# Rescheduling the mLSTM gate scan on the vector engine and the store of its running-maximum row

A Trainium2 kernel in raw Bass, reviewed for correctness before it was run.

## The reference

~~~python
import jax, jax.numpy as jnp
from jax import lax
import numpy as np
D_MODEL = 2048
BATCH = 1
SEQ = 256
DEPTH = 2
MEM_LEN = 256
HEAD_DIM = 128
RET_HEADS = 4
RET_WIDTH = RET_HEADS * HEAD_DIM
RET_CHUNK = 128
MLA_HEADS = 4
MLA_NOPE = 128
MLA_ROPE = 64
MLA_V = 128
MLA_Q_RANK = 384
MLA_KV_RANK = 128
MLA_WIDTH = MLA_HEADS * MLA_V
ATTN_BLOCK = 128
MLSTM_HEADS = 4
MLSTM_WIDTH = MLSTM_HEADS * HEAD_DIM
MLSTM_CHUNK = 128
CONV_WIDTH = 4
MEM_HEADS = 4
MEM_WIDTH = MEM_HEADS * HEAD_DIM
MIX_WIDTH = RET_WIDTH + MLA_WIDTH + MLSTM_WIDTH + MEM_WIDTH
ROPE_THETA = 10000.0
LN_EPS = 1e-5
RMS_EPS = 1e-6
DEEPNORM_ALPHA = (2 * DEPTH) ** 0.25
DEEPNORM_BETA = (8 * DEPTH) ** -0.25
IN_SPLITS = (RET_WIDTH, RET_WIDTH, RET_WIDTH,
             MLA_Q_RANK, MLA_KV_RANK, MLA_ROPE,
             MLSTM_WIDTH, MLSTM_WIDTH, MLSTM_WIDTH,
             MLSTM_HEADS, MLSTM_HEADS,
             MEM_WIDTH,
             MIX_WIDTH)
IN_WIDTH = sum(IN_SPLITS)
kernel_name = "hymba_ret_mla_mlstm_deepnorm"
def _split_cols(h, sizes):
    idx = np.cumsum(sizes)[:-1].tolist()
    return jnp.split(h, idx, axis=-1)
def _heads(t, n):
    b, s, _ = t.shape
    return t.reshape(b, s, n, -1).transpose(0, 2, 1, 3)
def _merge(t):
    b, n, s, d = t.shape
    return t.transpose(0, 2, 1, 3).reshape(b, s, n * d)
def _to_chunks(t, size):
    b, h, s = t.shape[:3]
    t = t.reshape(b, h, s // size, size, *t.shape[3:])
    return jnp.moveaxis(t, 2, 0)
def _from_chunks(t):
    n, b, h, size = t.shape[:4]
    return jnp.moveaxis(t, 0, 2).reshape(b, h, n * size, *t.shape[4:])
def _layernorm(x, g, b):
    xf = x.astype(jnp.float32)
    mu = xf.mean(-1, keepdims=True)
    var = jnp.mean(jnp.square(xf - mu), -1, keepdims=True)
    y = (xf - mu) * lax.rsqrt(var + LN_EPS) * g.astype(jnp.float32) + b.astype(jnp.float32)
    return y.astype(x.dtype)
def _rmsnorm(x, g):
    xf = x.astype(jnp.float32)
    y = xf * lax.rsqrt(jnp.mean(jnp.square(xf), -1, keepdims=True) + RMS_EPS) * g.astype(jnp.float32)
    return y.astype(x.dtype)
def _head_norm(h, g):
    n, d = h.shape[1], h.shape[3]
    mu = h.mean(-1, keepdims=True)
    var = jnp.mean(jnp.square(h - mu), -1, keepdims=True)
    return (h - mu) * lax.rsqrt(var + LN_EPS) * g.astype(jnp.float32).reshape(n, 1, d)
def _rope(t, positions):
    half = t.shape[-1] // 2
    freqs = ROPE_THETA ** (-jnp.arange(half, dtype=jnp.float32) / half)
    ang = positions.astype(jnp.float32)[:, None, :, None] * freqs
    cos, sin = jnp.cos(ang), jnp.sin(ang)
    tf = t.astype(jnp.float32)
    t1, t2 = tf[..., :half], tf[..., half:]
    return jnp.concatenate([t1 * cos - t2 * sin, t2 * cos + t1 * sin], -1).astype(t.dtype)
def _retention(q, k, v, positions):
    b, n, s, d = q.shape
    q = _rope(q, positions)
    k = _rope(k, positions) * d ** -0.5
    log_g = jnp.log1p(-jnp.exp2(-5.0 - jnp.arange(n, dtype=jnp.float32)))
    size = RET_CHUNK
    idx = jnp.arange(size, dtype=jnp.float32)
    rel = idx[:, None] - idx[None, :]
    decay_in = jnp.where(rel >= 0, jnp.exp(log_g[:, None, None] * jnp.maximum(rel, 0.0)), 0.0)
    decay_q = jnp.exp(log_g[:, None] * (idx + 1.0))[..., None]
    decay_k = jnp.exp(log_g[:, None] * (size - 1.0 - idx))[..., None]
    decay_chunk = jnp.exp(log_g * size)[:, None, None]
    def step(state, inp):
        qc, kc, vc = inp
        sc = jnp.einsum('bhqd,bhkd->bhqk', qc, kc) * decay_in
        out = jnp.einsum('bhqk,bhkd->bhqd', sc, vc) + jnp.einsum('bhqd,bhde->bhqe', qc, state) * decay_q
        state = decay_chunk * state + jnp.einsum('bhkd,bhke->bhde', kc * decay_k, vc)
        return state, out
    state0 = jnp.zeros((b, n, d, v.shape[-1]), jnp.float32)
    _, out = lax.scan(step, state0, (_to_chunks(q, size), _to_chunks(k, size), _to_chunks(v, size)))
    return _from_chunks(out)
def _causal_attention(q, k, v):
    b, n, s, d = q.shape
    nb = s // ATTN_BLOCK
    qb = jnp.moveaxis(q.reshape(b, n, nb, ATTN_BLOCK, d), 2, 0)
    kpos = jnp.arange(s)
    def one_block(args):
        qblk, bi = args
        sc = jnp.einsum('bhqd,bhkd->bhqk', qblk, k).astype(jnp.float32)
        qpos = bi * ATTN_BLOCK + jnp.arange(ATTN_BLOCK)
        sc = jnp.where(kpos[None, :] <= qpos[:, None], sc, -jnp.inf)
        p = jax.nn.softmax(sc, axis=-1).astype(v.dtype)
        return jnp.einsum('bhqk,bhkd->bhqd', p, v)
    out = lax.map(one_block, (qb, jnp.arange(nb)))
    return _from_chunks(out)
def _mla(c_q, c_kv, k_pe, q_norm_g, w_uq, kv_norm_g, w_ukv, positions):
    b, s, _ = c_q.shape
    q = (_rmsnorm(c_q, q_norm_g) @ w_uq).reshape(b, s, MLA_HEADS, MLA_NOPE + MLA_ROPE).transpose(0, 2, 1, 3)
    q = jnp.concatenate([q[..., :MLA_NOPE], _rope(q[..., MLA_NOPE:], positions)], -1)
    kv = (_rmsnorm(c_kv, kv_norm_g) @ w_ukv).reshape(b, s, MLA_HEADS, MLA_NOPE + MLA_V).transpose(0, 2, 1, 3)
    k_rot = _rope(k_pe[:, None], positions)
    k = jnp.concatenate([kv[..., :MLA_NOPE], jnp.broadcast_to(k_rot, (b, MLA_HEADS, s, MLA_ROPE))], -1)
    v = kv[..., MLA_NOPE:]
    return _causal_attention(q * (MLA_NOPE + MLA_ROPE) ** -0.5, k, v)
def _causal_conv(t, w, bias):
    kw, c = w.shape
    tp = jnp.pad(t, ((0, 0), (kw - 1, 0), (0, 0)))
    y = lax.conv_general_dilated(tp, w[:, None, :], window_strides=(1,), padding='VALID',
                                 dimension_numbers=('NWC', 'WIO', 'NWC'), feature_group_count=c)
    return y + bias
def _mlstm(q, k, v, i_pre, f_pre):
    b, n, s, d = q.shape
    size = MLSTM_CHUNK
    k = k * d ** -0.5
    log_f = jax.nn.log_sigmoid(f_pre)
    causal = jnp.tril(jnp.ones((size, size), bool))
    def step(carry, inp):
        c_st, n_st, m_st = carry
        qc, kc, vc, ic, fc = inp
        cum = jnp.cumsum(fc, -1)
        log_d = jnp.where(causal, cum[..., :, None] - cum[..., None, :] + ic[..., None, :], -jnp.inf)
        inter = cum + m_st[..., None]
        m_t = jnp.maximum(inter, log_d.max(-1))
        sc = jnp.einsum('bhqd,bhkd->bhqk', qc, kc) * jnp.exp(log_d - m_t[..., None])
        w_inter = jnp.exp(inter - m_t)
        num = jnp.einsum('bhqk,bhkd->bhqd', sc, vc) + w_inter[..., None] * jnp.einsum('bhqd,bhde->bhqe', qc, c_st)
        den = sc.sum(-1) + w_inter * jnp.einsum('bhqd,bhd->bhq', qc, n_st)
        h = num / jnp.maximum(jnp.abs(den), jnp.exp(-m_t))[..., None]
        cum_last = cum[..., -1]
        log_wk = cum_last[..., None] - cum + ic
        m_new = jnp.maximum(cum_last + m_st, log_wk.max(-1))
        wk = jnp.exp(log_wk - m_new[..., None])
        decay = jnp.exp(cum_last + m_st - m_new)
        c_st = decay[..., None, None] * c_st + jnp.einsum('bhkd,bhke->bhde', kc * wk[..., None], vc)
        n_st = decay[..., None] * n_st + jnp.einsum('bhkd,bhk->bhd', kc, wk)
        return (c_st, n_st, m_new), h
    carry0 = (jnp.zeros((b, n, d, v.shape[-1]), jnp.float32), jnp.zeros((b, n, d), jnp.float32),
              jnp.zeros((b, n), jnp.float32))
    _, h = lax.scan(step, carry0, (_to_chunks(q, size), _to_chunks(k, size), _to_chunks(v, size),
                                   _to_chunks(i_pre, size), _to_chunks(log_f, size)))
    return _from_chunks(h)
def _mem_attention(q, mem, w_mem_kv):
    k, v = jnp.split(mem @ w_mem_kv, 2, axis=-1)
    qh = _heads(q, MEM_HEADS) * HEAD_DIM ** -0.5
    kh, vh = _heads(k, MEM_HEADS), _heads(v, MEM_HEADS)
    sc = jnp.einsum('bhqd,bhkd->bhqk', qh, kh).astype(jnp.float32)
    p = jax.nn.softmax(sc, axis=-1).astype(vh.dtype)
    return jnp.einsum('bhqk,bhkd->bhqd', p, vh)
def _layer(x, mem, positions, w_in, ret_norm_g, mla_q_norm_g, mla_w_uq, mla_kv_norm_g, mla_w_ukv,
           ml_conv_w, ml_conv_b, ml_w_q, ml_w_k, ml_i_bias, ml_f_bias, ml_skip, ml_norm_g,
           w_mem_kv, w_out, ln_g, ln_b):
    f32 = jnp.float32
    b, s, _ = x.shape
    (r_q, r_k, r_v, a_cq, a_ckv, a_kpe, l_x, l_v, l_o, l_i, l_f, c_q, z) = _split_cols(x @ w_in, IN_SPLITS)
    ret = _retention(_heads(r_q, RET_HEADS).astype(f32), _heads(r_k, RET_HEADS).astype(f32),
                     _heads(r_v, RET_HEADS).astype(f32), positions)
    ret = _merge(_head_norm(ret, ret_norm_g))
    mla = _merge(_mla(a_cq, a_ckv, a_kpe, mla_q_norm_g, mla_w_uq, mla_kv_norm_g, mla_w_ukv,
                      positions)).astype(f32)
    xc = jax.nn.silu(_causal_conv(l_x, ml_conv_w, ml_conv_b))
    xc_h = xc.reshape(b, s, MLSTM_HEADS, HEAD_DIM)
    lq = jnp.einsum('bshd,hde->bhse', xc_h, ml_w_q).astype(f32)
    lk = jnp.einsum('bshd,hde->bhse', xc_h, ml_w_k).astype(f32)
    lv = _heads(l_v, MLSTM_HEADS).astype(f32)
    i_pre = jnp.swapaxes(l_i + ml_i_bias, 1, 2).astype(f32)
    f_pre = jnp.swapaxes(l_f + ml_f_bias, 1, 2).astype(f32)
    cell = _mlstm(lq, lk, lv, i_pre, f_pre) * jax.nn.sigmoid(_heads(l_o, MLSTM_HEADS).astype(f32))
    mls = _merge(_head_norm(cell, ml_norm_g)) + ml_skip.astype(f32) * xc.astype(f32)
    memo = _merge(_mem_attention(c_q, mem, w_mem_kv)).astype(f32)
    y = jnp.concatenate([ret, mla, mls, memo], axis=-1) * jax.nn.silu(z.astype(f32))
    y = y.astype(x.dtype) @ w_out
    return _layernorm(DEEPNORM_ALPHA * x + y, ln_g, ln_b)
def setup_inputs(seed: int = 0) -> dict:
    key = jax.random.key(seed)
    ks = jax.random.split(key, 24)
    f32 = jnp.float32
    def nrm(k, shape, std):
        return jax.random.normal(k, shape, f32) * std
    def gain(k, shape):
        return 1.0 + 0.02 * jax.random.normal(k, shape, f32)
    L = DEPTH
    return {
        "x": nrm(ks[0], (BATCH, SEQ, D_MODEL), 1.0),
        "mem": nrm(ks[1], (BATCH, MEM_LEN, D_MODEL), 1.0),
        "positions": jnp.tile(jnp.arange(SEQ, dtype=jnp.int32)[None, :], (BATCH, 1)),
        "w_in": nrm(ks[2], (L, D_MODEL, IN_WIDTH), D_MODEL ** -0.5),
        "ret_norm_g": gain(ks[3], (L, RET_WIDTH)),
        "mla_q_norm_g": gain(ks[4], (L, MLA_Q_RANK)),
        "mla_w_uq": nrm(ks[5], (L, MLA_Q_RANK, MLA_HEADS * (MLA_NOPE + MLA_ROPE)), MLA_Q_RANK ** -0.5),
        "mla_kv_norm_g": gain(ks[6], (L, MLA_KV_RANK)),
        "mla_w_ukv": nrm(ks[7], (L, MLA_KV_RANK, MLA_HEADS * (MLA_NOPE + MLA_V)), MLA_KV_RANK ** -0.5),
        "ml_conv_w": nrm(ks[8], (L, CONV_WIDTH, MLSTM_WIDTH), CONV_WIDTH ** -0.5),
        "ml_conv_b": nrm(ks[9], (L, MLSTM_WIDTH), 0.02),
        "ml_w_q": nrm(ks[10], (L, MLSTM_HEADS, HEAD_DIM, HEAD_DIM), HEAD_DIM ** -0.5),
        "ml_w_k": nrm(ks[11], (L, MLSTM_HEADS, HEAD_DIM, HEAD_DIM), HEAD_DIM ** -0.5),
        "ml_i_bias": nrm(ks[12], (L, MLSTM_HEADS), 0.1),
        "ml_f_bias": jnp.linspace(3.0, 6.0, MLSTM_HEADS, dtype=f32)[None, :] + nrm(ks[13], (L, MLSTM_HEADS), 0.1),
        "ml_skip": gain(ks[14], (L, MLSTM_WIDTH)),
        "ml_norm_g": gain(ks[15], (L, MLSTM_WIDTH)),
        "w_mem_kv": nrm(ks[16], (L, D_MODEL, 2 * MEM_WIDTH), D_MODEL ** -0.5),
        "w_out": nrm(ks[17], (L, MIX_WIDTH, D_MODEL), DEEPNORM_BETA * MIX_WIDTH ** -0.5),
        "ln_g": gain(ks[18], (L, D_MODEL)),
        "ln_b": nrm(ks[19], (L, D_MODEL), 0.02),
    }
def reference(x, mem, positions, w_in, ret_norm_g, mla_q_norm_g, mla_w_uq, mla_kv_norm_g, mla_w_ukv,
              ml_conv_w, ml_conv_b, ml_w_q, ml_w_k, ml_i_bias, ml_f_bias, ml_skip, ml_norm_g,
              w_mem_kv, w_out, ln_g, ln_b):
    for l in range(DEPTH):
        x = _layer(x, mem, positions, w_in[l], ret_norm_g[l], mla_q_norm_g[l], mla_w_uq[l],
                   mla_kv_norm_g[l], mla_w_ukv[l], ml_conv_w[l], ml_conv_b[l], ml_w_q[l], ml_w_k[l],
                   ml_i_bias[l], ml_f_bias[l], ml_skip[l], ml_norm_g[l], w_mem_kv[l], w_out[l],
                   ln_g[l], ln_b[l])
    return x
_drawn_inputs = setup_inputs
def setup_inputs(seed=0):
    import zlib
    import numpy as np
    out = dict(_drawn_inputs(seed))
    spreads = {}
    factors = {'mem': 3.695,
     'ret_norm_g': 8.0,
     'mla_q_norm_g': 8.0,
     'mla_kv_norm_g': 8.0,
     'ml_conv_b': 8.0,
     'ml_i_bias': 64.0,
     'ml_skip': 23.343,
     'ml_norm_g': 8.0,
     'w_mem_kv': 3.553}
    for name, (base, spread) in spreads.items():
        noise = np.random.default_rng([zlib.crc32(name.encode()), seed]).standard_normal(out[name].shape)
        drawn = base * np.exp(spread * noise) if base else spread * noise
        out[name] = __import__('jax').numpy.asarray(drawn.astype(out[name].dtype))
    for name, factor in factors.items():
        out[name] = (out[name] * factor).astype(out[name].dtype)
    return out
~~~

## The kernel before

This version passed the check below.

Parts that the change does not touch are left out, as marked.

~~~python
from contextlib import ExitStack
import numpy as np
import concourse.bass as bass
from concourse import mybir
F32 = mybir.dt.float32
F32R = mybir.dt.float32r
I32 = mybir.dt.int32
ALU = mybir.AluOpType
ACT = mybir.ActivationFunctionType
AX = mybir.AxisListType
P = 128
DEPTH = 2
D_MODEL = 2048
SEQ = 256
MEM_LEN = 256
HEADS = 4
HD = 128
NOPE, ROT = 128, 64
QRANK, KVRANK = 384, 128
TAPS = 4
NT = SEQ // P
KT = D_MODEL // P
GROUPS = 4
W = HEADS * HD
THETA = 10000.0
LN_EPS, RMS_EPS = 1e-5, 1e-6
ALPHA = (2 * DEPTH) ** 0.25
MLA_SCALE = float(NOPE + ROT) ** -0.5
HEAD_SCALE = float(HD) ** -0.5
PAD = TAPS - 1
TRI = 3 * P
MASKED = 1e30
_sizes = (W, W, W, QRANK, KVRANK, ROT, W, W, W, HEADS, HEADS, W, GROUPS * W)
_names = ("rq", "rk", "rv", "aq", "akv", "ape", "lx", "lv", "lo", "li", "lf", "cq", "z")
COL = dict(zip(_names, np.concatenate([[0], np.cumsum(_sizes)[:-1]]).tolist()))
AKV_W = 256
SMALL = AKV_W - KVRANK
C_GATE, C_CQ = ROT, ROT + 2 * HEADS
QHEAD = SMALL - C_CQ
FEAT = W // 2
def _halves(*names):
    return [(f"{n}{q}", FEAT, "feat") for n in names for q in range(2)]
CHUNKS = [("memv", W, "tok"), ("memk", W, "tok"), *_halves("lx", "cq"),
          ("akv", AKV_W, "tok"), ("aq", QRANK - QHEAD, "tok"), ("lv", W, "tok"), ("lo", W, "tok"),
          ("rq", W, "tok"), ("rk", W, "tok"), ("rv", W, "tok"),
          ("z0", W, "tok"), ("z3", W, "tok"), ("z2", W, "tok"), *_halves("z1_"),
          ("out0", 512, "tok"), ("out1", 512, "tok"), ("out2", 512, "tok"),
          ("out3", 256, "tok"), ("out4", 256, "tok")]
NCH = len(CHUNKS)
CI = {c[0]: i for i, c in enumerate(CHUNKS)}
OUT0 = CI["out0"]
OUTCOL = [0, 512, 1024, 1536, 1792]
NOUT = len(OUTCOL)
OUT_ORDER = [12, 13, 14, 15, 0, 1, 2, 3, 8, 9, 10, 11, 4, 5, 6, 7]
SPAN = [KT // 2 if layout == "feat" else KT for _, _, layout in CHUNKS]
WIDTH = [2 * w if layout == "feat" else w for _, w, layout in CHUNKS]
SLOT_AT = np.concatenate([[0], np.cumsum(SPAN)]).tolist()
LAST = NCH - 1
WIDE_OUT = LAST - 1
PLACE = [(c, k) for c in range(LAST) for k in range(SPAN[c])]
SLOTS = len(PLACE)
def width(l, c):
    return 2 * WIDTH[c] if l < DEPTH - 1 and c == WIDE_OUT else WIDTH[c]
PAIRS = SLOTS // 2
RAW = 4
RING = 5
AHEAD = 4
CHUNK_AT = np.concatenate([[0], np.cumsum([n * P * w for n, w in zip(SPAN, WIDTH)])]).tolist()
C_RETG, C_CG, C_CONVW, C_CONVB, C_SKIP, C_MLG, C_IB, C_FB = 0, 4, 8, 24, 28, 32, 36, 37
C_LNG, C_LNB = 38, 38 + KT
NCOLS = 38 + 2 * KT
K_DECAY = 0
K_TRI = K_DECAY + HEADS * TRI
K_BIG = K_TRI + TRI
NCONST = K_BIG + TRI
FR, FM = HD // 2, ROT // 2
PE_AT = {}
FIRST_PE, FIRST_ACT, FIRST_DVE = {}, {}, {}
LATER_PE, LATER_ACT, LATER_DVE = {}, {}, {}
def _put(table, slot, *step):
    table.setdefault(slot, []).append(step)
for _j in range(8):
    _put(LATER_PE, 16 + 2 * _j, "xT", _j)
for _h in range(HEADS):
    _put(PE_AT, (71, 75, 81, 87)[_h], "mem_scores", _h)
    _put(PE_AT, 153 + 6 * _h, "mla_scores", _h)
for _s, *_step in [
        (106, "mem_out", 0), (113, "mem_out", 1),
        (72, "ml_fold", 0), (89, "ml_q", 0), (89, "ml_q", 1),
        (91, "gateT", 0), (105, "gate_cols", 0),
        (112, "ml_scores", 0), (112, "ml_scores", 1), (121, "ml_scores", 2), (121, "ml_scores", 3),
        (121, "ml_out", 0), (121, "ml_out", 1), (129, "ml_out", 2), (129, "ml_out", 3),
        (132, "mla_qr", 0), (132, "mla_qr", 1), (135, "mla_kn", 0), (135, "mla_kn", 1),
        (138, "mla_qn", 0), (138, "mla_qn", 1), (142, "mla_v", 0), (142, "mla_v", 1),
        (184, "mla_out", 0), (196, "mla_out", 1),
        (190, "ret_scores", 0), (190, "ret_scores", 1), (200, "ret_scores", 2), (200, "ret_scores", 3),
        (197, "ret_out", 0), (207, "ret_out", 1)]:
    _put(PE_AT, _s, *_step)
NBANK = 4
ACT_AT = {}
for _j in range(8):
    _put(LATER_ACT, 8 + 3 * _j // 2, "normalise", _j)
    _put(LATER_ACT, 21 + 2 * _j, "x_hi", _j)
    _put(FIRST_ACT, 15 + 2 * _j, "x_hi", _j)
    if _j:
        _put(FIRST_ACT, 2 * _j - 1, "m_hi", _j + 1)
_put(FIRST_ACT, 0, "m_hi", 1)
_put(FIRST_ACT, 44, "rotary", 0)
for _h in range(HEADS):
    _put(ACT_AT, (78, 82, 88, 94)[_h], "mem_exp", _h)
    _put(ACT_AT, (102, 103, 110, 111)[_h], "mem_pT", _h)
    _put(ACT_AT, 160 + 6 * _h, "mla_exp", _h)
for _s, *_step in [
        (44, "part", "lx", 0), (52, "part", "lx", 1),
        (60, "part", "cq", 0), (68, "part", "cq", 1),
        (236, "part", "z1_", 0), (244, "part", "z1_", 1),
        (53, "memk", 0), (55, "memk", 1),
        (65, "silu_conv", 0), (66, "silu_conv", 1), (62, "cq", 0), (70, "cq", 1), (84, "akv", 0), (85, "akv", 1),
        (77, "ml_fold", 0), (93, "ml_q", 0), (94, "ml_q", 1),
        (97, "softplus", 0), (100, "gate_floor", 0), (100, "aq", 0), (101, "aq", 1),
        (114, "ml_decay", 0), (115, "ml_decay", 1), (119, "ml_decay", 2), (120, "ml_decay", 3),
        (116, "lv", 0), (117, "lv", 1), (122, "wukv", 0), (124, "wukv", 1), (126, "ckvT", 0), (132, "lo", 0), (133, "lo", 1),
        (138, "mla_kn", 0), (140, "mla_kn", 1), (141, "mla_qn", 0), (143, "mla_qn", 1),
        (145, "mla_v", 0), (147, "mla_v", 1), (150, "qrT", 0), (151, "kpeT", 0),
        (180, "rv", 0), (181, "rv", 1), (184, "rkT", 0), (186, "rkT", 1),
        (196, "silu", 0, 0), (197, "silu", 0, 1), (227, "silu", 3, 0), (228, "silu", 3, 1),
        (240, "silu", 2, 0), (241, "silu", 2, 1), (241, "silu", 1, 0), (246, "silu", 1, 1),
        (231, "y_hi", 0), (232, "y_hi", 1), (234, "y_hi", 2), (236, "y_hi", 3),
        (245, "y_hi", 4), (246, "y_hi", 5), (251, "y_hi", 6), (252, "y_hi", 7)]:
    _put(ACT_AT, _s, *_step)
DVE_AT = {}
for _j in range(8):
    _put(LATER_DVE, 21 + 2 * _j, "x_lo", _j)
    _put(FIRST_DVE, 16 + 2 * _j, "x_lo", _j)
    _put(FIRST_DVE, 22 + 2 * _j, "angles", _j)
    if _j > 2:
        _put(FIRST_DVE, 2 * _j - 1, "m_lo", _j + 1)
    _put(DVE_AT, (49, 50, 51, 52, 55, 57, 59, 60)[_j], "conv", _j)
    _put(LATER_DVE, 248 + _j, "gain", _j)
    _put(LATER_DVE, 256 + 2 * _j, "offset", _j)
for _h in range(HEADS):
    _put(DVE_AT, (76, 80, 86, 92)[_h], "mem_max", _h)
    _put(DVE_AT, (80, 84, 90, 96)[_h], "mem_norm", _h)
    _put(DVE_AT, (81, 85, 93, 97)[_h], "turn_head", "mem", _h)
    _put(DVE_AT, (103, 104, 111, 112)[_h], "lo", "mem_pT", _h)
    _put(DVE_AT, 158 + 6 * _h, "mla_max", _h)
    _put(DVE_AT, 162 + 6 * _h, "mla_norm", _h)
    _put(DVE_AT, 163 + 6 * _h, "turn_head", "mla", _h)
for _s, *_step in [
        (20, "memv", 0), (22, "memv", 1),
        (36, "turn", "memk"), (211, "turn", "z3"), (228, "turn", "z2"), (45, "joined", "lx", 0), (53, "joined", "lx", 1),
        (61, "joined", "cq", 0), (69, "joined", "cq", 1),
        (237, "joined", "z1_", 0), (245, "joined", "z1_", 1),
        (110, "mem_out", 0), (118, "mem_out", 1),
        (123, "lo", "wukv", 0), (125, "lo", "wukv", 1), (128, "lo", "ckvT", 0),
        (54, "lo", "memk", 0), (56, "lo", "memk", 1), (63, "lo", "cq", 0), (71, "lo", "cq", 1),
        (86, "rms", 0), (88, "ckv", 0), (89, "kpe_rope", 0),
        (95, "gates", 0), (98, "gate_scan", 0), (99, "gate_scan", 1), (100, "gate_scan", 2), (113, "ones", 0),
        (102, "rms", 1), (107, "cqn", 0), (108, "cqn", 1), (109, "turn", "c"), (120, "cT", 0), (122, "cT", 1), (109, "gate_cols", 0),
        (112, "ml_gap", 0), (113, "ml_gap", 1), (119, "ml_gap", 2), (120, "ml_gap", 3),
        (117, "ml_weigh", 0), (118, "ml_weigh", 1), (124, "ml_weigh", 2), (126, "ml_weigh", 3), (126, "skip", 0),
        (127, "ml_out", 0), (128, "ml_out", 1), (132, "ml_out", 2), (134, "ml_out", 3),
        (136, "cell_gate", 0), (137, "cell_gate", 1), (139, "cell_stats", 0), (140, "cell_stats", 1),
        (142, "cell_norm", 0), (144, "cell_norm", 1), (145, "turn", "cell"),
        (137, "q_rope", 0), (138, "q_rope", 1), (139, "turn_rotary", 0),
        (162, "cellT", 0), (168, "cellT", 1),
        (148, "rope_rq", 0), (150, "rope_rq", 1), (152, "turn", "rq"),
        (165, "rope_rk", 0), (167, "rope_rk", 1), (170, "turn", "rk"),
        (188, "mla_out", 0), (200, "mla_out", 1),
        (193, "ret_weigh", 0), (195, "ret_weigh", 1), (203, "ret_weigh", 2), (205, "ret_weigh", 3),
        (202, "ret_stats", 0), (204, "ret_norm", 0), (212, "ret_stats", 1), (214, "ret_norm", 1), (215, "ret_gate", 0), (216, "turn", "ret"),
        (229, "gate", 3, 0), (230, "gate", 3, 1), (242, "gate", 2, 0), (243, "gate", 2, 1),
        (244, "gate", 1, 0), (248, "gate", 1, 1),
        (232, "y_lo", 0), (233, "y_lo", 1), (235, "y_lo", 2), (237, "y_lo", 3),
        (246, "y_lo", 4), (247, "y_lo", 5), (252, "y_lo", 6), (253, "y_lo", 7)]:
    _put(DVE_AT, _s, *_step)
TURNS = ("c", "cell", "rq", "rk", "ret", "rot", "mla0", "mla1", "memk", "z3", "z2", "mem0", "mem1")
TURN_COLS = {n: 6 * P if n == "rot" or n[:3] == "mla" else 4 * SEQ for n in TURNS}
READ_FROM_ACC = ("memk", "z3", "z2")
TURN_OUT_AT = {47: "mem0", 53: "mem1", 23: "memk", 59: "c", 74: "rot", 77: "cell", 81: "rq", 89: "mla0", 90: "rk", 95: "mla1",
               110: "z3", 112: "ret", 118: "z2"}
TURN_IN_AT = {50: "mem0", 56: "mem1", 26: "memk", 61: "c", 76: "rot", 79: "cell", 83: "rq", 92: "mla0", 93: "rk", 98: "mla1",
              113: "z3", 115: "ret", 121: "z2"}
KEPT_PAIRS = (4, 5, 6, 7, 0, 1, 2, 3)
KEPT_SLOTS = (270, 272, 274, 278, 280, 282, 284, 286)
for _n, _t in enumerate(KEPT_SLOTS):
    _put(LATER_ACT, _t, "kept_hi", _n)
    _put(LATER_DVE, _t + 1, "kept_lo", _n)
for _k in range(3):
    _put(ACT_AT, 45 + _k, "wuq", _k)
    _put(DVE_AT, 46 + _k, "lo", "wuq", _k)
_put(ACT_AT, 125, "cqT", 0)
_put(DVE_AT, 129, "lo", "cqT", 0)
HI_STEPS = [step for slot in sorted(ACT_AT) for step in ACT_AT[slot] if step[0] in ("memk", "cq", "mem_pT", "wukv", "ckvT", "wuq", "cqT")]
for _c in range(NOUT - 1):
    if _c < NOUT - 2:
        _put(DVE_AT, SLOT_AT[OUT0 + _c + 1] + 4, "residual", _c)
    else:
        _put(LATER_DVE, SLOTS + AHEAD - 1, "residual", _c)
def _both(own, every):
    return {t: own.get(t, []) + every.get(t, []) for t in {*own, *every}}
PE_STEPS = [_both(own, PE_AT) for own in (FIRST_PE, LATER_PE)]
ACT_STEPS = [_both(own, ACT_AT) for own in (FIRST_ACT, LATER_ACT)]
DVE_STEPS = [_both(own, DVE_AT) for own in (FIRST_DVE, LATER_DVE)]
JOBS = [(l, *step) for l in range(DEPTH) for slot in sorted(PE_STEPS[l]) for step in PE_STEPS[l][slot]]
JOB = {job: j for j, job in enumerate(JOBS)}
MEM_PIECES = [(0, 2), (2, 2), (4, 2), (6, 2), (8, 4), (12, 4)]
MEM_PARTS = [(0, 1), (1, 1), *((k, 2) for k in range(2, KT, 2))]
FINAL_WIDTH = [1024, 512]
BY_MATMUL = 2
FIRST_BY_MATMUL = 1664
FINAL = [(i, n) for i in range(NT) for n in range(0, D_MODEL, FINAL_WIDTH[i])]
def pair_at(l, m):
    c, k = PLACE[2 * m]
    w = width(l, c)
    return CHUNK_AT[c] + k * P * w, w
def two_pi_parts():
    first = 6.28125
    second = 253.0 / 2 ** 17
    return first, second, 2.0 * np.pi - first - second
PI_IN = 3.1415925
class Signal:
    def __init__(self, sem, per_layer, before=0, step=1):
        self.sem, self.per_layer, self.before, self.step = sem, per_layer, before, step
    def at(self, layer, i):
        return layer * (self.per_layer * self.step) + (self.before + i + 1) * self.step
def build_trunk(nc, a, out):
    ctx = ExitStack()
    with ctx:
        def sb(name, shape, dt=F32):
            return ctx.enter_context(nc.sbuf_tensor(name, shape, dt))
        def signal(name, per_layer, before=0, step=1):
            return Signal(ctx.enter_context(nc.semaphore(name)), per_layer, before, step)
        mv, rstd = sb("mv", [P, 8, 2]), sb("rstd", [P, 8])
        ln_stats, nmax = sb("ln_stats", [P, NT, NOUT, 6]), sb("nmax", [P, 2, 2])
        with nc.sbuf_tensor("Xr", [P, 4096], F32R) as Xr:
            pass
        X = sb("X", [P, NT, D_MODEL])
        xx = sb("xx", [P, KT, 2, SEQ], F32R)
        xh, xl = xx[:, :, 0, :], xx[:, :, 1, :]
        with nc.sbuf_tensor("gb0", [P, 2 * D_MODEL], F32) as gb0_place:
            pass
        mm = sb("mm", [P, KT, 2, MEM_LEN], F32R)
        mh, ml = mm[:, :, 0, :], mm[:, :, 1, :]
        with nc.sbuf_tensor("Yr", [P, 3328], F32R) as Yr:
            pass
        Y = sb("Y", [P, KT * SEQ])
        raw = sb("raw", [P, RAW, 2 * 512])
        hi, lo = sb("hi", [P, RING, 512], F32R), sb("lo", [P, RING, 512], F32R)
        const = sb("const", [P, NCONST])
        ident_buf = sb("ident", [P, P])
        def both(i, size):
            with nc.sbuf_tensor(f"B{i}r", [P, 4 * SEQ], F32R) as same_place:
                pass
            return sb(f"B{i}", [P, size]), same_place
        row_of = {i: both(i, 4 * SEQ) for i in (1, 2, 4, 5, 6, 7, 8, 9)}
        row_of[0] = both(0, NT * HEADS * (HD + 1))
        cols, stats = sb("cols", [P, NCOLS]), sb("stats", [P, 8, 6])
        row_of[3] = both(3, 4 * (SEQ + PAD))
        gcol, freq = sb("gcol", [P, 4, HEADS]), sb("freq", [P, FR + FM])
        B, Br = zip(*(row_of[i] for i in range(10)))
        qr = sb("qr", [P, NT, HEADS * ROT])
        qrT = sb("qrT", [P, 2, SEQ])
        krr = sb("krr", [P, NT, P])
        krT = sb("krT", [P, 2, SEQ])
        prob = sb("prob", [P, 2, 512])
        pTl = sb("pTl", [P, 2, 512], F32R)
        with nc.sbuf_tensor("pTh", [P, 2, 512], F32R) as pTh:
            pass
        probT = sb("probT", [P, 2, 512])
        tmp = sb("tmp", [P, 512])
        cos, sin = sb("cos", [P, NT, FR + FM]), sb("sin", [P, 2, NT, FR + FM])
        small = sb("small", [P, NT, SMALL])
        rsum, rinv = sb("rsum", [P, 2, 2]), sb("rinv", [P, 2, 2])
        sumsq, rms = sb("sumsq", [P, 3, NT]), sb("rms", [P, 2, NT])
        den = sb("den", [P, 2, NT])
        ln_mv = sb("ln_mv", [P, NT, 2])
        ln_nmu, ln_rstd, ln_shift = sb("ln_nmu", [P, NT]), sb("ln_rstd", [P, NT]), sb("ln_shift", [P, NT])
# ... lines 279 to 293 left out
        LX = B[3][:, 0:4 * (SEQ + PAD)].rearrange("p (j t) -> p j t", j=4)
# ... lines 295 to 349 left out
        acc = ctx.enter_context(nc.psum_tensor("acc", [P, 2, 2, 512], F32))
        work = ctx.enter_context(nc.psum_tensor("work", [P, NBANK, 512], F32))
# ... lines 352 to 430 left out
            return work[:, bank_of(l, job)[0], :]
        def wait_job(eng, l, *jobs):
            eng.wait_ge(job_done.sem, job_done.at(0, max(JOB[(l, *job)] for job in jobs)))
        def wait_read(eng, l, *jobs):
            last = {}
            for job in jobs:
                b, u = bank_of(l, job)
                last[b] = max(u, last.get(b, 0))
            for b, u in last.items():
                eng.wait_ge(bank_read[b].sem, bank_read[b].at(0, u))
        def free_bank(l, *job):
            return bank_read[bank_of(l, job)[0]].sem
        def wait_chunk(eng, l, c):
            eng.wait_ge(tile_used.sem, tile_used.at(l, SLOT_AT[c + 1] - 1))
        def acc_turn(l, c):
            return divmod(l * LAST + c, 2)
        def wait_acc_free(eng, l, c):
            n, p = acc_turn(l, c)
            eng.wait_ge(acc_read[p].sem, acc_read[p].at(0, 2 * n - 1))
        def wait_acc_read(eng, l, c, halves=2):
            n, p = acc_turn(l, c)
            eng.wait_ge(acc_read[p].sem, acc_read[p].at(0, 2 * n + halves - 1))
        def acc_sem(l, name):
            return acc_read[acc_turn(l, CI[name])[1]].sem
        def A(l, name, i):
            return acc[:, acc_turn(l, CI[name])[1], i, :]
        JOINED = [("lx", 0), ("lx", 1), ("cq", 0), ("cq", 1), ("z1_", 0), ("z1_", 1)]
        def wait_joined(eng, l, name, q):
            eng.wait_ge(joined.sem, joined.at(l, JOINED.index((name, q))))
        def sums(name, q):
            if name == "lx":
                return LX[:, 2 * q:2 * q + 2, PAD:PAD + SEQ]
            if name[0] == "z":
                return yT[:, 4 * int(name[1]) + 2 * q:4 * int(name[1]) + 2 * q + 2, :]
            return heads(B[5])[:, 2 * q:2 * q + 2, :]
        def uq_high(l):
            place = Xr[:, :] if l == 0 else mm[:, KT // 2:, :, :].rearrange("p k a t -> p (k a t)")
            return (place[:, 0:2304].rearrange("p (k h e) -> p k h e", k=3, h=HEADS),
                    place[:, 2304:3072].rearrange("p (k t) -> p k t", k=3))
        uq_low = (Yr[:, 1024:3328].rearrange("p (k h e) -> p k h e", k=3, h=HEADS),
                  Br[8][:, 0:768].rearrange("p (k t) -> p k t", k=3))
        def operand(l, name, i):
            if name == "wukv":
                return (wukv[:, 2 * i:2 * i + 2], wukvp[0][:, 2 * i:2 * i + 2], wukvp[1][:, 2 * i:2 * i + 2],
                        kv_split.sem)
            if name == "wuq":
                return wuq[:, i], uq_high(l)[0][:, i], uq_low[0][:, i], uq_split.sem
            if name == "cqT":
                return cT[:, 0:3, :], uq_high(l)[1], uq_low[1], uq_split.sem
            if name == "ckvT":
                return cT[:, 3, :], ckvp[0], ckvp[1], kv_split.sem
            if name in ("memk", "cq"):
                h, rest = {"memk": mKT, "cq": cQT}[name]
                if name == "memk":
                    return turned_tokens(name, i), by_square(h, i), by_square(rest, i), kq_split.sem
                return sums(name, i), h[:, 2 * i:2 * i + 2, :], rest[:, 2 * i:2 * i + 2, :], kq_split.sem
            if name == "mem_pT":
                h, rest = (x[:, i % 2, :].rearrange("p (n a r) -> p n a r", n=4, a=4) for x in (pTh, pTl))
                return turned_head("mem", i), h, rest, pt_split.sem
            return A(l, "memv", i), mV[0][:, i, :], mV[1][:, i, :], acc_sem(l, "memv")
        block = ctx.enter_context(nc.Block())
        def load_x(eng, cb):
            eng.dma_start(X[:, :, cb * 512:(cb + 1) * 512],
                          a["x"][:, cb * 512:(cb + 1) * 512].rearrange("(i p) n -> p i n", p=P))\
                .then_inc(x_in[cb].sem, 16)
        def mem_part(n):
            k, count = MEM_PARTS[n]
            return slice(k, k + count), memT[k // 4][:, k % 4 * SEQ:(k % 4 + count) * SEQ].rearrange("p (k t) -> p k t", k=count)
        def load_mem(eng, q):
            k, n = MEM_PIECES[q]
            eng.dma_start(memT[k // 4][:, k % 4 * SEQ:(k % 4 + n) * SEQ], a["mem_t"][:, k * SEQ:(k + n) * SEQ])\
               .then_inc(memb_in[q].sem, 16)
        @block.sync
        def _(sp):
            for l in range(DEPTH):
                for m in range(PAIRS):
                    if l or m >= RAW:
                        sp.wait_ge(lo_done.sem, lo_done.at(l, 2 * m + 1 - 2 * RAW))
                    at, w = pair_at(l, m)
                    src = a["w"][l:l + 1, at:at + 2 * P * w].rearrange("o (p n) -> p (o n)", p=P)
                    if l == 0 and m == 0:
                        sp.dma_start(raw[:, 0, 0:w], src[:, 0:w]).then_inc(raw_head.sem, 16)
                        sp.dma_start(raw[:, 0, w:2 * w], src[:, w:2 * w]).then_inc(raw_full[0].sem, 16)
                    else:
                        sp.dma_start(raw[:, m % RAW, 0:2 * w], src).then_inc(raw_full[m % RAW].sem, 16)
                    if l == 0 and 1 <= m < 5:
                        load_mem(sp, m + 1)
                    if m == 4:
                        sp.dma_start(cols[:, :], a["cols"][l:l + 1, :].rearrange("o (p n) -> p (o n)", p=P))\
                          .then_inc(cols_in.sem, 16)
                    if l == 0 and m in (5, 6, 7, 8):
                        q = m - 5
                        sp.dma_start(Y[:, q * 1024:(q + 1) * 1024], a["x_t"][:, q * 1024:(q + 1) * 1024])\
                          .then_inc(xT_in[q].sem, 16)
                    if l == 0 and m == 9:
                        sp.dma_start(pos[:, :], a["pos"]).then_inc(rotary_in.sem, 16)
                        sp.dma_start(freq[:, :], a["freq"]).then_inc(rotary_in.sem, 16)
                    if l == 0 and m == 14:
                        sp.dma_start(ident, a["ident"]).then_inc(ident_in.sem, 16)
                    if l == 0 and m == 16:
                        sp.dma_start(const[:, :], a["const"]).then_inc(const_in.sem, 16)
                    if l == 0 and m in (99, 101, 103, 105):
                        wait_job(sp, l, ("mla_qn", 1))
                        load_x(sp, (m - 99) // 2)
                    if m == 20:
                        sp.dma_start(B[6][:, 0:1024], a["lw"][l:l + 1, :].rearrange("o (p n) -> p (o n)", p=P))\
                          .then_inc(lw_in.sem, 16)
                    if m == 22:
                        if l == 0:
                            sp.wait_ge(x_lo.sem, x_lo.at(0, 7))
                        else:
                            sp.wait_ge(y_lo.sem, y_lo.at(l - 1, 7))
                        sp.dma_start(Y[:, 0:1024], a["wukv"][l:l + 1, :].rearrange("o (p n) -> p (o n)", p=P))\
                          .then_inc(mlaw_in.sem, 16)
                        sp.dma_start(Y[:, 1024:3328], a["wuq"][l:l + 1, :].rearrange("o (p n) -> p (o n)", p=P))\
                          .then_inc(mlaw_in.sem, 16)
                    if l == 1 and m == 32:
                        wait_chunk(sp, l, CI["memk"])
                        sp.dma_start(gb0_place[:, :], a["gb"][0:1, :].partition_broadcast(P).rearrange("p o n -> p (o n)"))\
                          .then_inc(gb0_in.sem, 16)
                    if m == 54:
                        sp.wait_ge(scan_done.sem, scan_done.at(l, 0))
                        sp.dma_start(a["mrow"], row[1]).then_inc(mrow_out.sem, 16)
                    if m == 57:
                        sp.wait_ge(mrow_out.sem, mrow_out.at(l, 0))
                        wait_job(sp, l, ("ml_q", 1))
                        sp.dma_start(B[3][:, 0:1024], a["mrow"].rearrange("h t -> (h t)").partition_broadcast(P))\
                          .then_inc(mrow_in.sem, 16)
                    if m in TURN_OUT_AT:
                        name = TURN_OUT_AT[m]
                        sp.wait_ge(squared[name].sem, squared[name].at(l, squared[name].per_layer - 1))
                        sp.dma_start(a["turn"][TURNS.index(name), :, 0:TURN_COLS[name]], squares[name]).then_inc(turn_out[name].sem, 16)
                    if m in TURN_IN_AT:
                        name = TURN_IN_AT[m]
                        sp.wait_ge(turn_out[name].sem, turn_out[name].at(l, 0))
                        if name == "z3":
                            wait_job(sp, l, ("ret_scores", HEADS - 1))
                        if name == "mla1":
                            wait_job(sp, l, ("mla_scores", HEADS - 1))
                        if name == "mem0":
                            wait_job(sp, l, ("mem_scores", HEADS - 1))
                        if name == "rot":
                            wait_job(sp, l, ("mla_qn", 1))
                        n = TURN_COLS[name] // 4
                        for b in range(4):
                            sp.dma_start(turn_to[name][b * 32:(b + 1) * 32, :].rearrange("c (a n) -> c a n", a=4),
                                         a["turn"][TURNS.index(name), :, b * n:(b + 1) * n]
                                         .rearrange("(a c) n -> c a n", a=4)).then_inc(turn_in[name].sem, 16)
                    if l == DEPTH - 1 and m in (130, 132, 134, 136):
                        q = (m - 130) // 2
                        sp.wait_ge(gated.sem, gated.at(l, 5))
                        at = CHUNK_AT[LAST] + KEPT_PAIRS[2 * q] * 2 * P * WIDTH[LAST]
                        sp.dma_start(B[4 + q][:, 0:1024].rearrange("p (m n) -> p m n", m=2),
                                     a["w"][l:l + 1, at:at + 4 * P * WIDTH[LAST]].rearrange("o (m p n) -> p (o m) n", m=2, p=P))\
                          .then_inc(kept_in[q].sem, 16)
                    if l == DEPTH - 1 and m == 140:
                        sp.wait_ge(y_lo.sem, y_lo.at(l, 7))
                        sp.dma_start(Y[:, :], a["gb"][l:l + 1, :].partition_broadcast(P)
                                     .rearrange("p o n -> p (o n)")).then_inc(gb_in.sem, 16)
            for b, (i, n) in enumerate(FINAL):
                if i == 0 and b:
                    sp.wait_ge(finished.sem, 2)
                    sp.dma_start(out[0:P, n:FIRST_BY_MATMUL], X[:, 0, n:FIRST_BY_MATMUL]).then_inc(stored.sem, 16)
                    sp.wait_ge(copied.sem, 1)
                    sp.dma_start(out[0:P, FIRST_BY_MATMUL:D_MODEL], X[:, 0, FIRST_BY_MATMUL:D_MODEL]).then_inc(stored.sem, 16)
                    continue
                elif i == 0:
                    sp.wait_ge(finished.sem, 1)
                elif b < 2 + BY_MATMUL:
                    continue
                else:
                    sp.wait_ge(finished.sem, b - BY_MATMUL + 1)
                sp.dma_start(out[i * P:(i + 1) * P, n:n + FINAL_WIDTH[i]], X[:, i, n:n + FINAL_WIDTH[i]])\
                  .then_inc(stored.sem, 16)
            sp.wait_ge(stored.sem, (len(FINAL) + 1) * 16)
        @block.gpsimd
        def _(pool):
            pool.wait_ge(ready.sem, 1)
            def root(dst, src, n):
                return pool.tensor_tensor(dst, src, half[:, 0:n], ALU.pow)
            for l in range(DEPTH):
                for r in range(2):
                    pool.wait_ge(var_done.sem, var_done.at(l, r))
                    root(rms[:, r, :], sumsq[:, r, :], NT).then_inc(rms_done.sem, 1)
                pool.wait_ge(cell_var.sem, cell_var.at(l, 0))
                root(rstd[:, :], stats[:, :, 0], 8).then_inc(cell_pow.sem, 1)
                for r in range(2):
                    pool.wait_ge(ret_var.sem, ret_var.at(l, r))
                    root(rstd[:, 0:4], stats[:, 0:4, 0], 4).then_inc(ret_pow.sem, 1)
                if l == DEPTH - 1:
                    for i in range(NT):
                        pool.wait_ge(ln_var.sem, ln_var.at(l, i))
                        root(ln_rstd[:, i:i + 1], ln_stats[:, i, 0, 0:1], 1).then_inc(ln_pow.sem, 1)
                    break
                pool.wait_ge(ln_var.sem, ln_var.at(l, 0))
                root(ln_rstd[:, :], ln_stats[:, :, 0, 0], NT).then_inc(ln_pow.sem, 1)
                pool.wait_ge(ln_mean.sem, ln_mean.at(l, 0))
                pool.wait_ge(ln_pow.sem, ln_pow.at(l, 0))
                pool.tensor_tensor(ln_shift[:, :], ln_nmu[:, :], ln_rstd[:, :], ALU.mult).then_inc(ln_done.sem, 1)
        @block.scalar
        def _(act):
            for q in range(2):
                load_mem(act, q)
            act.wait_ge(ready.sem, 1)
            act.activation(warm[:, :], half[:, 0:1], ACT.Copy)
            links = [0]
            def link(ins):
                ins.then_inc(act_own.sem, 1)
                links[0] += 1
                act.wait_ge(act_own.sem, links[0])
            def m_hi(n):
                k, part = mem_part(n)
                q = max(q for q, (first, _) in enumerate(MEM_PIECES) if first <= k.start)
                act.wait_ge(memb_in[q].sem, 16)
                act.activation(mh[:, k, :], part, ACT.Copy).then_inc(mem_hi.sem, 1)
            m_hi(0)
            for l in range(DEPTH):
                def normalise(b):
                    cb, i = divmod(b, 2)
                    blk = X[:, i, cb * 512:(cb + 1) * 512]
                    if b == 0:
                        act.wait_ge(ln_done.sem, ln_done.at(l, -1))
                    act.activation(blk, blk, ACT.Identity, scale=ln_rstd[:, i:i + 1], bias=ln_shift[:, i:i + 1])\
                       .then_inc(normed.sem, 1)
                def rotary(_):
                    act.wait_ge(angles.sem, 1)
                    act.activation(cos[:, :, :], angle[:, 1, :, :], ACT.Sin)
                    act.activation(sin[:, 0, :, :], angle[:, 0, :, :], ACT.Sin, scale=-1.0)
                    act.activation(sin[:, 1, :, :], angle[:, 0, :, :], ACT.Sin).then_inc(tables.sem, 1)
                def x_hi_(j):
                    if l == 0:
                        act.wait_ge(xT_in[j // 2].sem, 16)
                        act.activation(xh[:, 2 * j:2 * j + 2, :], xT0[:, j, :].rearrange("p (k t) -> p k t", k=2),
                                       ACT.Copy).then_inc(x_hi.sem, 1)
                        return
                    wait_job(act, l, ("xT", j))
                    act.wait_ge(cols_in.sem, cols_in.at(l, 0))
                    for k in (2 * j, 2 * j + 1):
                        m = act.activation(xh[:, k, :], bank(l, ("xT", j))[:, (k % 2) * 256:(k % 2 + 1) * 256], ACT.Identity,
                                           scale=cols[:, C_LNG + k:C_LNG + k + 1], bias=cols[:, C_LNB + k:C_LNB + k + 1])
                    m.then_inc(x_hi.sem, 1)
# ... lines 672 to 1142 left out
        def _(dve):
# ... lines 1144 to 1182 left out
            for l in range(DEPTH):
# ... lines 1184 to 1358 left out
                def kpe_rope(_):
# ... lines 1360 to 1371 left out
                    m.then_inc(kpe_done.sem, 1)
                def gates(_):
                    wait_job(dve, l, ("gateT", 0), ("ml_fold", 0))
                    dve.wait_ge(turn_out["mem0"].sem, turn_out["mem0"].at(l, 0))
# ... lines 1376 to 1380 left out
                    dve.scalar_tensor_tensor(row[2], row[1], -1.0, row[1], ALU.mult, ALU.max).then_inc(gate_abs.sem, 1)
                def gate_scan(part):
                    if part == 0:
                        link(dve.tensor_scalar(row[1], row[1], 0.0, None, ALU.min))
# ... lines 1385 to 1391 left out
                def skip(_):
# ... lines 1393 to 1395 left out
                    m.then_inc(skip_done.sem, 1)
                def ones(_):
                    wait_job(dve, l, ("mem_scores", HEADS - 1))
                    dve.wait_ge(pt_split.sem, pt_split.at(l, 3))
# ... lines 1400 to 1565 left out
                steps = {"angles": angles_, "lo": lo_of, "x_lo": x_lo_, "m_lo": m_lo, "gain": gain, "offset": offset, "kept_lo": kept_lo_, "y_lo": y_lo_, "memv": memv, "mem_max": mem_max, "mem_norm": mem_norm,
                         "mem_out": out_pair("mem_out", memo), "conv": conv, "rms": rms_, "ckv": ckv, "cqn": cqn_,
                         "kpe_rope": kpe_rope, "gates": gates, "gate_scan": gate_scan, "skip": skip, "ones": ones,
                         "turn": turn, "turn_head": turn_head, "turn_rotary": turn_rotary, "cT": cT_, "gate_cols": gate_cols, "ml_gap": ml_gap, "ml_weigh": ml_weigh, "ml_out": ml_out,
                         "cell_gate": cell_gate, "cell_stats": cell_stats, "cell_norm": cell_norm, "cellT": cellT,
# ... lines 1571 to 1644 left out
def constants():
# ... lines 1646 to 1656 left out
    blocks = {"ident": np.eye(P), "const": np.concatenate([dec, tri, big], 1), "freq": np.tile(freqs, (P, 1))}
    return {name: v.astype(np.float32) for name, v in blocks.items()}
def kernel(**inputs):
# ... lines 1660 to 1697 left out
    for name, v in arrays.items():
        v = np.ascontiguousarray(v)
        maps[f"in_{name}"] = v
        args[name] = nc.dram_tensor(f"in_{name}", v.shape, mybir.dt.from_np(v.dtype), kind="ExternalInput").ap()
    args["turn"] = nc.dram_tensor("turn", (len(TURNS), P, 4 * SEQ), F32, kind="Internal").ap()
    args["mrow"] = nc.dram_tensor("mrow", (HEADS, SEQ), F32, kind="Internal").ap()
    out = nc.dram_tensor("out_x", (SEQ, D_MODEL), F32, kind="ExternalOutput").ap()
# ... lines 1705 to 1708 left out
~~~

## The change

The mLSTM gate recurrence runs on the vector engine in three parts, placed between weight-split slots. The change moves each part one slot later (99, 100, 101), which gives the scalar engine's `softplus` at slot 97 more time before its result is needed. The sync engine's store of the resulting row to `mrow` moves one weight pair later, from 54 to 55. The arithmetic and buffers stay as they were.

~~~diff
--- before.py
+++ after.py
@@ -154,9 +154,9 @@
         (110, "mem_out", 0), (118, "mem_out", 1),
         (123, "lo", "wukv", 0), (125, "lo", "wukv", 1), (128, "lo", "ckvT", 0),
         (54, "lo", "memk", 0), (56, "lo", "memk", 1), (63, "lo", "cq", 0), (71, "lo", "cq", 1),
         (86, "rms", 0), (88, "ckv", 0), (89, "kpe_rope", 0),
-        (95, "gates", 0), (98, "gate_scan", 0), (99, "gate_scan", 1), (100, "gate_scan", 2), (113, "ones", 0),
+        (95, "gates", 0), (99, "gate_scan", 0), (100, "gate_scan", 1), (101, "gate_scan", 2), (113, "ones", 0),
         (102, "rms", 1), (107, "cqn", 0), (108, "cqn", 1), (109, "turn", "c"), (120, "cT", 0), (122, "cT", 1), (109, "gate_cols", 0),
         (112, "ml_gap", 0), (113, "ml_gap", 1), (119, "ml_gap", 2), (120, "ml_gap", 3),
         (117, "ml_weigh", 0), (118, "ml_weigh", 1), (124, "ml_weigh", 2), (126, "ml_weigh", 3), (126, "skip", 0),
         (127, "ml_out", 0), (128, "ml_out", 1), (132, "ml_out", 2), (134, "ml_out", 3),
@@ -547,9 +547,9 @@
                     if l == 1 and m == 32:
                         wait_chunk(sp, l, CI["memk"])
                         sp.dma_start(gb0_place[:, :], a["gb"][0:1, :].partition_broadcast(P).rearrange("p o n -> p (o n)"))\
                           .then_inc(gb0_in.sem, 16)
-                    if m == 54:
+                    if m == 55:
                         sp.wait_ge(scan_done.sem, scan_done.at(l, 0))
                         sp.dma_start(a["mrow"], row[1]).then_inc(mrow_out.sem, 16)
                     if m == 57:
                         sp.wait_ge(mrow_out.sem, mrow_out.at(l, 0))
~~~

## The check

The check is the build for the chip, then a run in the instruction-level simulator with its race detector on. The run must end, and the outputs must be finite and agree with the reference within bounds. The ways it can end:

A. it passes
B. a data race: two accesses to the same memory (SBUF, PSUM or DRAM) that nothing orders, a PSUM bank conflict among them
C. a semaphore race: a wait that different increments can meet, or an increment or clear that is not ordered with a wait and can change what the wait sees
D. deadlock or hang: instructions wait on each other for ever, whether the build finds the cycle, the simulator stops, or the run times out
E. NaN or inf turns up in an output or on the way
F. wrong values: finite, but they differ from the reference by more than the check allows
G. a read of memory that was never written or still holds another tile's data, or an access out of bounds
H. the build refuses the kernel: no space, an operand or instruction that the hardware rules do not allow, or a check of the builder such as low-precision accumulation
I. the chip stops the program with an error

## The review, before the run

The change touches only positions in hand-placed instruction streams. The risk is therefore a semaphore wait that the new order can no longer satisfy, or an ordering that was only implied by position.

**DVE order against itself.** The neighbours are `turn_head mem 3` at 97 and `rms 1` at 102, and the table has nothing else between them. The order of DVE steps is unchanged, so the `link` chain and its counts are unchanged. Only the weight-tile `lo` splits move relative to the scan.

**`softplus` to part 0.** ACT runs it at 97 and DVE now uses it at 99. This is looser than before and safe.

**SP, `scan_done`.** Before loading pair 55, SP waits `lo_done.at(l, 2 * m + 1 - 2 * RAW)`, which is tile 103. Part 2 at slot 101 precedes that in the DVE stream, so the `scan_done` wait adds no cycle. At m = 57 SP still waits for `mrow_out` before reading `mrow` into `B[3]`. The DRAM write and read stay ordered, with one 16-count increment per layer.

**Other SP traffic.** `mem1` goes out at 53 and comes back at 56. The moved store crosses only the raw load of pair 55, so no other buffer changes its order.

**PE and later users.** `gate_cols` is at PE slot 105 and DVE slot 109, and `ml_gap` starts at 112. All lie after slot 101.

**ACT `gate_floor`: least trusted.** It stays at `(100, "gate_floor", 0)`. Its body is not shown, but its name and place suggest exp(-m_t), the floor of the denominator. That needs the running maximum added to the cumulative gate, a natural product of the last scan part. Before, part 2 was also at DVE slot 100. Same-slot ACT-on-DVE placement appears elsewhere, as in `ml_gap 2` and `ml_decay 2`, both at 119. Now part 2 is at 101, one slot after its probable reader.

The two streams are coupled every tile. DVE's low part of tile t needs the high part that ACT makes for tile t.

- If both engines split a tile and then run its steps, ACT does hi(100) and stops in `gate_floor` for part 2. DVE does lo(100) and part 1, then needs hi(101) for lo(101). ACT issues hi(101) only after `gate_floor`. Part 2 comes after lo(101), so the cycle closes.
- If both run steps before the split, ACT stops before hi(100). DVE runs part 1 and stops at lo(100), before part 2. This is also a cycle.
- Only ACT splitting first with DVE running steps first would escape, since part 2 would then precede lo(101). ACT running steps first with DVE splitting first would already have hung at the same-slot pairs.

The ring of five tiles does not help, because ACT cannot pass its own in-order wait to make another high part. In the split-then-steps case PE runs out at tile 101. SP then blocks before pair 54, which needs `lo_done` for tile 2*54+1-8 = 101, so it never reaches the moved store. This would happen in layer 0, on the first pass.

It passes if `gate_floor` needs only part 1, or if the loops use the escaping order. Neither can be excluded from the visible lines.

**Races.** The `mrow` store is still gated by `scan_done`, and `B[3]` by `mrow_out` and the `ml_q` job. A later writer of `row[1]` could have relied on the earlier store, but the chain through `mrow_in` is unchanged.

**Values, shapes, space.** No operand, allocation, dtype or arithmetic changes, so wrong values, NaN, unwritten reads and build refusals are unlikely.

Chances: A 22%, B 4%, C 1%, D 70%, E 0.5%, F 1%, G 0.5%, H 0.5%, I 0.5%.

Forecast: D

## The result

The version deadlocked.

~~~text
DeadlockException: Deadlock detected!
simulate(): machine quiescent with 50 timeline(s) still parked — deadlock:
  core 0 I-1301: parked on SemWait { wait: SyncWait { sync_type: semaphore, id: 175, ant_name: Some("scan_done"), wait_mode: sem_ge_imm, wait_value: Some(1), wait_reg: None }, receive_overhead_ns: 8 }
  core 0 I-1303: parked on DeviceAcquire { device: Engine { engine: Activation, component: WAIT_STAGE }, role: OTHER, parts: DeviceParts { mask: 65535, mode: 0 } }
  core 0 I-1305: parked on DeviceAcquire { device: Engine { engine: Activation, component: WAIT_STAGE }, role: OTHER, parts: DeviceParts { mask: 65535, mode: 0 } }
  core 0 I-1307: parked on DeviceAcquire { device: Engine { engine: Activation, component: WAIT_STAGE }, role: OTHER, parts: DeviceParts { mask: 65535, mode: 0 } }
  core 0 I-192: parked on SemWait { wait: SyncWait { sync_type: semaphore, id: 105, ant_name: Some("lo_done"), wait_mode: sem_ge_imm, wait_value: Some(110), wait_reg: None }, receive_overhead_ns: 0 }
  core 0 I-3947: parked on DeviceAcquire { device: Engine { engine: PE, component: WAIT_STAGE }, role: OTHER, parts: DeviceParts { mask: 65535, mode: 0 } }
  core 0 I-3947: parked on SemWait { wait: SyncWait { sync_type: semaphore, id: 104, ant_name: Some("hi_done"), wait_mode: sem_ge_imm, wait_value: Some(102), wait_reg: None }, receive_overhead_ns: 29 }
  core 0 I-3948: parked on DeviceAcquire { device: Engine { engine: PE, component: WAIT_STAGE }, role: OTHER, parts: DeviceParts { mask: 65535, mode: 0 } }
  core 0 I-3949: parked on DeviceAcquire { device: Engine { engine: PE, component: WAIT_STAGE }, role: OTHER, parts: DeviceParts { mask: 65535, mode: 0 } }
  core 0 I-3950: parked on DeviceAcquire { device: Engine { engine: PE, component: WAIT_STAGE }, role: OTHER, parts: DeviceParts { mask: 65535, mode: 0 } }
  core 0 I-3952: parked on DeviceAcquire { device: Engine { engine: PE, component: WAIT_STAGE }, role: OTHER, parts: DeviceParts { mask: 65535, mode: 0 } }
  core 0 I-3953: parked on DeviceAcquire { device: Engine { engine: PE, component: WAIT_STAGE }, role: OTHER, parts: DeviceParts { mask: 65535, mode: 0 } }
  core 0 I-3955: parked on DeviceAcquire { device: Engine { engine: PE, component: WAIT_STAGE }, role: OTHER, parts: DeviceParts { mask: 65535, mode: 0 } }
  core 0 I-3956: parked on DeviceAcquire { device: Engine { engine: PE, component: WAIT_STAGE }, role: OTHER, parts: DeviceParts { mask: 65535, mode: 0 } }
  core 0 I-3961: parked on DeviceAcquire { device: Engine { engine: PE, comp
~~~

## The repair

A later version passed the same check. Against the failing version:

~~~diff
--- before.py
+++ after.py
@@ -111,19 +111,19 @@
     _put(ACT_AT, (102, 103, 110, 111)[_h], "mem_pT", _h)
     _put(ACT_AT, 160 + 6 * _h, "mla_exp", _h)
 for _s, *_step in [
         (44, "part", "lx", 0), (52, "part", "lx", 1),
         (60, "part", "cq", 0), (68, "part", "cq", 1),
         (236, "part", "z1_", 0), (244, "part", "z1_", 1),
         (53, "memk", 0), (55, "memk", 1),
         (65, "silu_conv", 0), (66, "silu_conv", 1), (62, "cq", 0), (70, "cq", 1), (84, "akv", 0), (85, "akv", 1),
         (77, "ml_fold", 0), (93, "ml_q", 0), (94, "ml_q", 1),
-        (97, "softplus", 0), (100, "gate_floor", 0), (100, "aq", 0), (101, "aq", 1),
+        (97, "softplus", 0), (103, "gate_floor", 0), (100, "aq", 0), (101, "aq", 1),
         (114, "ml_decay", 0), (115, "ml_decay", 1), (119, "ml_decay", 2), (120, "ml_decay", 3),
         (116, "lv", 0), (117, "lv", 1), (122, "wukv", 0), (124, "wukv", 1), (126, "ckvT", 0), (132, "lo", 0), (133, "lo", 1),
         (138, "mla_kn", 0), (140, "mla_kn", 1), (141, "mla_qn", 0), (143, "mla_qn", 1),
         (145, "mla_v", 0), (147, "mla_v", 1), (150, "qrT", 0), (151, "kpeT", 0),
         (180, "rv", 0), (181, "rv", 1), (184, "rkT", 0), (186, "rkT", 1),
         (196, "silu", 0, 0), (197, "silu", 0, 1), (227, "silu", 3, 0), (228, "silu", 3, 1),
         (240, "silu", 2, 0), (241, "silu", 2, 1), (241, "silu", 1, 0), (246, "silu", 1, 1),
         (231, "y_hi", 0), (232, "y_hi", 1), (234, "y_hi", 2), (236, "y_hi", 3),
         (245, "y_hi", 4), (246, "y_hi", 5), (251, "y_hi", 6), (252, "y_hi", 7)]:
~~~

## Why

**The lines.** The change moves the scan to `(99, "gate_scan", 0), (100, "gate_scan", 1), (101, "gate_scan", 2)` on DVE. The ACT table still has `(100, "gate_floor", 0)`. The bodies of `gate_floor` and of the scan's last part are left out. The run and the repair together show that `gate_floor` waits for `scan_done`, which the scan raises.

**Code order.**
- ACT: high part of tile 100, then `gate_floor` at slot 100, then `aq 0`, then the high part of tile 101.
- DVE: slot 100 with scan part 1, then the low part of tile 101, then scan part 2 at slot 101.

The low part of a tile is taken to need ACT's high part of the same tile; that wait is in the left-out lines. ACT is the first waiter. It stops in `gate_floor` until scan part 2, which lies later in DVE's stream. DVE cannot reach part 2, because it first needs the high part of tile 101, which lies behind `gate_floor` in ACT's stream. Each holds what the other needs.

Before the change, part 2 was at DVE slot 100. The tile split between part 1 at slot 99 and part 2 was that of tile 100, whose high part ACT makes before `gate_floor`, so part 2 could finish while ACT waited. One slot later, the split of tile 101 also lies ahead of part 2, and its high part lies behind `gate_floor`.

**The message.**
- I-1301 is parked on `scan_done` with `wait_value: Some(1)`, which is the count for layer 0. I-1303, I-1305 and I-1307 are parked on the Activation wait stage, so I-1301 is taken to be the ACT instruction at the head of that queue.
- PE's I-3947 waits for `hi_done` 102. If `hi_done` has the default `before=0`, this is tile 101: high parts 0 to 100 were made and the next was not. That also says ACT splits a tile before it runs that slot's steps.
- I-192 waits for `lo_done` 110. Taken as SP's raw-load wait with `before=0`, this gives 2m - 6 = 110, so m = 58. That is impossible, since the store at m = 55 needs the same missing `scan_done`. A `before` of 8 would put SP at m = 54, needing tile 101's low part, which fits the cycle. The constructor of `lo_done` is left out, so this is not settled.

PE and SP are then victims. Neither is needed to close the cycle.

**The repair.** It has one line: `gate_floor` moves from 100 to 103. ACT now makes the high parts of tiles 101 to 103 before it waits. DVE can therefore split tile 101, run part 2 and raise `scan_done`. This cures the fault: the wait itself stays, and its producer now comes first. The scan slots 99, 100, 101 and `if m == 55:` are unchanged in the version that passed, so neither is wrong in itself. Under the split-then-steps reading, slot 101 for `gate_floor` would also do (not run). So would putting part 2 back at slot 100 (not run).

**Not settled.** The printed message is cut off before any line that can be tied to DVE, so DVE's exact parked instruction is not seen. The `before` values of `hi_done` and `lo_done` are not shown either.

## On a chip

It would very likely hang on a chip too, because the cycle consists of real semaphore waits in in-order streams and is no mere objection of the checker. This rests on the code and the tool message, and on the Trainium skill: "PSUM — Partial Sum Buffer" says that the ScalarE and VectorE queues are strict FIFO, and "Debugging Trainium Hangs" names unsatisfiable semaphore waits as a cause of kernel hangs that end in a timeout. No chip run is shown.

## The review in hindsight

The review was right, in both letter and place. The deciding step was to look past the moved DVE entries to their reader on the other engine: "Now part 2 is at 101, one slot after its probable reader." It then worked out the cycle through the tile split: "ACT issues hi(101) only after `gate_floor`. Part 2 comes after lo(101), so the cycle closes."

Its split-then-steps case also said "PE runs out at tile 101", which agrees with `hi_done` 102 under the default count. It listed the one loop order that would escape and could not exclude it from the printed lines; the run excludes it. It correctly cleared the store at m = 55, which the repair leaves alone.

Its statement that SP stops "before pair 54" is not confirmed. The printed value 110 fits it only if `lo_done` starts with a `before` of 8.

## What to carry to other kernels

When a step moves later in one engine's hand-placed stream, find every step on other engines that waits for its signal and compare their slots again, even where no wait was edited. If the two engines also exchange something every slot, such as the two halves of a split tile, one slot of delay can put an exchange between the waiter and its producer and close a cycle. Consider moving the consumer together with the producer, then check the consumer's own readers in the same way. A deep tile ring does not help when the part that the producer needs lies behind the wait in the waiting engine's in-order stream.
